# A change to a kernel

A Trainium2 kernel in Tile. Each change is traced through the code before it is run; then its result is given, and at the end why.

## The inputs

From the reference program:

~~~python
D_MODEL = 1024
BATCH = 1
SEQ = 2048
DEPTH = 2
CHUNK = 64
HEAD_DIM = 64
D_MIX = D_MODEL
A_WIDTH = D_MIX // 4
R_WIDTH = 3 * D_MIX // 8
F_WIDTH = 3 * D_MIX // 8
A_GROUPS = A_WIDTH // HEAD_DIM
R_HEADS = R_WIDTH // HEAD_DIM
F_HEADS = F_WIDTH // HEAD_DIM
A_BLOCK = 128
Q_BLOCK = 128
ROPE_THETA = 10000.0
EPS = 1e-6
A_COLS = 3 * A_WIDTH
R_COLS = 4 * R_WIDTH
F_COLS = 4 * F_WIDTH + F_HEADS
D_IN = A_COLS + R_COLS + F_COLS
kernel_name = "hybrid_gmlp_retention_fox_block"
_drawn_inputs = setup_inputs
def setup_inputs(seed: int = 0) -> dict:
    key = jax.random.key(seed)
    ks = jax.random.split(key, 9)
    f32 = jnp.float32
    x = jax.random.normal(ks[0], (BATCH, SEQ, D_MODEL), f32)
    pre_gain = 1.0 + 0.02 * jax.random.normal(ks[1], (DEPTH, D_MODEL), f32)
    post_gain = 1.0 + 0.02 * jax.random.normal(ks[2], (DEPTH, D_MODEL), f32)
    w_in = jax.random.normal(ks[3], (DEPTH, D_MODEL, D_IN), f32) * (D_MODEL ** -0.5)
    b_forget = 3.0 + 0.5 * jax.random.normal(ks[4], (DEPTH, F_HEADS), f32)
    a_norm_gain = 1.0 + 0.02 * jax.random.normal(ks[5], (DEPTH, A_GROUPS, HEAD_DIM), f32)
    a_spatial_w = jax.random.normal(ks[6], (DEPTH, A_GROUPS, A_BLOCK, A_BLOCK), f32) * (A_BLOCK ** -0.5)
    a_spatial_b = 1.0 + 0.02 * jax.random.normal(ks[7], (DEPTH, A_GROUPS, A_BLOCK), f32)
    w_out = jax.random.normal(ks[8], (DEPTH, D_MIX, D_MODEL), f32) * (D_MIX ** -0.5)
    return {"x": x, "pre_gain": pre_gain, "post_gain": post_gain, "w_in": w_in,
            "b_forget": b_forget, "a_norm_gain": a_norm_gain, "a_spatial_w": a_spatial_w,
            "a_spatial_b": a_spatial_b, "w_out": w_out}
def setup_inputs(seed=0):
    import zlib
    import numpy as np
    out = dict(_drawn_inputs(seed))
    spreads = {}
    factors = {}
    for name, (base, spread) in spreads.items():
        noise = np.random.default_rng([zlib.crc32(name.encode()), seed]).standard_normal(out[name].shape)
        drawn = base * np.exp(spread * noise) if base else spread * noise
        out[name] = __import__('jax').numpy.asarray(drawn.astype(out[name].dtype))
    for name, factor in factors.items():
        out[name] = (out[name] * factor).astype(out[name].dtype)
    return out
~~~

## The kernel

This version passes the check below.

~~~python
from contextlib import ExitStack
import numpy as np
import concourse.bass as bass
import concourse.tile as tile
from concourse import mybir
from concourse._compat import with_exitstack
from concourse.masks import make_identity
F32 = mybir.dt.float32
F32R = mybir.dt.float32r
AF = mybir.ActivationFunctionType
ALU = mybir.AluOpType
AX = mybir.AxisListType
PSUM = bass.MemoryType.PSUM
DRAM = bass.MemoryType.DRAM
P = 128
SEQ = 2048
DM = 1024
NT = SEQ // P
KT = DM // P
HD = 64
NSB = 4
EPS = 1e-6
BIG = 1e30
NU = 50
LEAD = 20
class Background:
    def __init__(self):
        self.active = []
    def add(self, gen):
        try:
            next(gen)
            self.active.append(gen)
        except StopIteration:
            pass
    def tick(self):
        for gen in list(self.active):
            try:
                next(gen)
            except StopIteration:
                self.active.remove(gen)
    def drain(self):
        while self.active:
            self.tick()
def wait(n):
    for _ in range(n):
        yield
@with_exitstack
def trunk(ctx, tc, a, out):
    nc = tc.nc
    mm = nc.tensor.matmul
    depth = a["w_in"].shape[0]
    const = ctx.enter_context(tc.tile_pool(name="const", bufs=1))
    dram = ctx.enter_context(tc.tile_pool(name="dram", bufs=1, space=DRAM))
    ps = ctx.enter_context(tc.tile_pool(name="ps", bufs=8, space=PSUM))
    big = ctx.enter_context(tc.tile_pool(name="big", bufs=4))
    tp = ctx.enter_context(tc.tile_pool(name="tp", bufs=2))
    up = ctx.enter_context(tc.tile_pool(name="up", bufs=NU))
    ctx.enter_context(tc.manual_schedule())
    bg = Background()
    def U(name, dt=F32):
        return up.tile([P, 512], dt, name=name, tag="u")
    def bank(name):
        return ps.tile([P, 512], F32, name=name, tag="b")
    def big_tile(name, dt=F32):
        return big.tile([P, KT, 512], dt, name=name, tag="big")
    def small(name, shape, bufs=4):
        return tp.tile(shape, F32, name=name, tag=name, bufs=bufs)
    def heads(ap):
        return ap.rearrange("p (h d) -> p h d", d=HD)
    ident = const.tile([P, P], F32, name="ident")
    make_identity(nc, ident)
    mhalf = const.tile([P, 2], F32, name="mhalf")
    nc.vector.memset(mhalf, -0.5)
    def load_const(name, shape, src):
        t = const.tile(shape, F32, name=name)
        nc.gpsimd.dma_start(out=t, in_=src)
        return t
    def bcast(src, n, tag, bufs=1):
        t = const.tile([P, n], F32, name=tag, tag=tag, bufs=bufs)
        nc.gpsimd.dma_start(out=t, in_=src.partition_broadcast(P))
        return t
    def load_x(src):
        xs = []
        for g in range(2):
            x = U("x")
            nc.sync.dma_start(out=x, in_=src[:, g * 512:(g + 1) * 512])
            xs.append(x)
        return xs
    def rstd_from(ss):
        rs = small("rs", [P, 1])
        nc.gpsimd.tensor_tensor(out=rs, in0=ss[:, 0:1], in1=ss[:, 1:2], op=ALU.add)
        nc.gpsimd.tensor_scalar(out=rs, in0=rs, scalar1=1.0 / DM, scalar2=EPS, op0=ALU.mult, op1=ALU.add)
        nc.gpsimd.tensor_tensor(out=rs, in0=rs, in1=mhalf[:, 0:1], op=ALU.pow)
        return rs
    def sum_squares(halves):
        ss = small("ss", [P, 2])
        for g in range(2):
            sq = U("sq")
            nc.scalar.activation(out=sq, in_=halves[g], func=AF.Square, accum_out=ss[:, g:g + 1])
        return ss
    def norm(xs, gain, hT, t, lag):
        rs = rstd_from(sum_squares(xs))
        hs = []
        for g in range(2):
            h = U("h")
            nc.vector.scalar_tensor_tensor(out=h, in0=xs[g], scalar=rs, in1=gain[:, g * 512:(g + 1) * 512],
                                           op0=ALU.mult, op1=ALU.mult)
            hs.append(h)
        yield from wait(lag)
        for g in range(2):
            pt = bank("pt")
            for k in range(4):
                c = slice(k * P, (k + 1) * P)
                nc.tensor.transpose(pt[:, c], hs[g][:, c], ident)
            nc.scalar.copy(out=hT[t // 4][:, 4 * g:4 * g + 4, (t % 4) * P:(t % 4 + 1) * P],
                           in_=pt.rearrange("p (k c) -> p k c", c=P))
            if g == 0 and lag:
                yield
    def split(src, view=None, on_pool=False):
        H = U("H", F32R)
        L = U("L", F32R)
        n = 1
        for s_ in src.shape[1:]:
            n *= s_
        v = lambda t: t[:, :n] if len(src.shape) == 2 else t[:, :n].rearrange("p (k c) -> p k c", c=src.shape[2])
        nc.scalar.copy(out=v(H), in_=src)
        eng = nc.gpsimd if on_pool else nc.vector
        eng.tensor_tensor(out=v(L), in0=src, in1=v(H), op=ALU.subtract)
        return H, L
    def weight_gen(pieces, dst, order=None):
        pend = []
        for k in range(KT + 1):
            if k < KT:
                f = U("wf")
                off = 0
                for src, w in pieces:
                    ap = src[k]
                    o_ = f[:, off:off + w]
                    if len(ap.shape) == 3:
                        o_ = o_.rearrange("p (c e) -> p c e", c=ap.shape[1])
                    nc.sync.dma_start(out=o_, in_=ap)
                    off += w
                pend.append(f[:, :off])
            if k > 0:
                dst.append(split(pend[k - 1], on_pool=True))
            yield
    def in_proj(l, hT, w0, first_tiles):
        w_in = a["w_in"][l].rearrange("(k p) e -> k p e", p=P)
        rz = w_in[:, :, 768:2304].rearrange("k p (c e) -> k p c e", c=4)
        az = w_in[:, :, 0:768].rearrange("k p (c e) -> k p c e", c=3)
        chunks = [("q", [(w_in[:, :, 2304:2688], 384)]), ("k", [(w_in[:, :, 2688:3072], 384)]),
                  ("v", [(w_in[:, :, 3072:3456], 384), (w_in[:, :, 3840:3846], 6)]),
                  ("g", [(w_in[:, :, 3456:3840], 384)])]
        chunks += [(("r", m), [(rz[:, :, :, m * P:(m + 1) * P], 512)]) for m in range(3)]
        chunks += [(("a", m), [(az[:, :, :, m * P:(m + 1) * P], 384)]) for m in range(2)]
        W = [w0] + [[] for _ in chunks[1:]]
        qk = [[dram.tile([2, 2, HD, SEQ], F32, name=f"qk{l}{w}{m}") for m in range(3)] for w in range(2)]
        vscr = dram.tile([SEQ, 6, P], F32, name=f"vscr{l}")
        cscr = dram.tile([6, SEQ], F32, name=f"cscr{l}")
        gscr = [dram.tile([512, 384], F32, name=f"gscr{l}{s}") for s in range(NSB)]
        y = [dram.tile([512, DM], F32, name=f"y{l}{s}") for s in range(NSB)]
        lg = const.tile([P, 6, NT], F32, name="lg", tag="lg")
        bf = bcast(a["b_forget"][l], 6, "bf")
        qbds = tp.tile([P, 2, 2, P], F32, name="qbds", tag="qbds", bufs=1)
        nc.gpsimd.memset(qbds, 0.0)
        def qk_post(which, m, b, z):
            zH = U("zH", F32R)
            zL = U("zL", F32R)
            if which == 0:
                nc.scalar.activation(out=zH, in_=z, func=AF.Copy, scale=-0.125)
                nc.vector.scalar_tensor_tensor(out=zL, in0=z, scalar=-0.125, in1=zH, op0=ALU.mult, op1=ALU.subtract)
            else:
                nc.scalar.copy(out=zH, in_=z)
                nc.vector.tensor_tensor(out=zL, in0=z, in1=zH, op=ALU.subtract)
            for e in range(2):
                for i, zz in enumerate((zH, zL)):
                    nc.sync.dma_start(out=qk[which][m][e, i, :, b * 512:(b + 1) * 512],
                                      in_=zz[e * HD:(e + 1) * HD, :].bitcast(F32))
        hs = None
        for which in range(2):
            for b in range(4):
                if hs is None:
                    hs = [split(hT[b][:, k]) for k in range(KT)]
                nxt = []
                wg = None
                for m in range(3):
                    z = bank("z")
                    c = slice(m * P, (m + 1) * P)
                    if m == 2 and b == 3:
                        wg = weight_gen(chunks[which + 1][1], W[which + 1])
                        next(wg)
                    for k in range(KT):
                        wH, wL = W[which][k]
                        H, L = hs[k]
                        mm(z, lhsT=wH[:, c], rhs=H, start=(k == 0), stop=False)
                        mm(z, lhsT=wH[:, c], rhs=L, start=False, stop=False)
                        mm(z, lhsT=wL[:, c], rhs=H, start=False, stop=(k == KT - 1))
                        if m == 2 and (which, b) != (1, 3):
                            nxt.append(split(hT[(b + 1) % 4][:, k]))
                        if wg:
                            next(wg)
                        bg.tick()
                    if m == 0 and which == 0 and first_tiles and b < 3:
                        first_tiles(b + 1)
                    qk_post(which, m, b, z)
                hs = nxt
        def v_post(t, z):
            vv = tp.tile([P, 6, 2, HD], F32R, name="vv", tag="w3")
            zv = heads(z[:, 0:384])
            nc.scalar.copy(out=vv[:, :, 0], in_=zv)
            nc.vector.tensor_tensor(out=vv[:, :, 1], in0=zv, in1=vv[:, :, 0], op=ALU.subtract)
            nc.vector.tensor_tensor(out=lg[:, :, t], in0=z[:, 384:390], in1=bf, op=ALU.add)
            nc.sync.dma_start(out=vscr[t * P:(t + 1) * P].rearrange("p h d -> p (h d)"),
                              in_=vv.rearrange("p h i d -> p (h i d)").bitcast(F32))
            if t == NT - 1:
                yield from cum_forget()
            yield
        def cum_forget():
            lgf = lg.rearrange("p h t -> p (h t)")
            e1 = tp.tile([P, 96], F32, name="e1", tag="at")
            nc.scalar.activation(out=e1, in_=lgf, func=AF.Abs)
            nc.scalar.activation(out=e1, in_=e1, func=AF.Exp, scale=-1.0)
            nc.scalar.activation(out=e1, in_=e1, func=AF.Ln, bias=1.0)
            nc.vector.scalar_tensor_tensor(out=lgf, in0=lgf, scalar=0.0, in1=e1, op0=ALU.min, op1=ALU.subtract)
            yield from wait(16)
            pt = bank("ct")
            nc.tensor.transpose(pt[:96, :P], lgf, ident)
            lt = tp.tile([96, P], F32, name="lt", tag="at")
            nc.scalar.copy(out=lt, in_=pt[:96, :P])
            cs = tp.tile([96, P], F32, name="cs", tag="kT")
            nc.vector.tensor_tensor_scan(out=cs, data0=lt, data1=lt, initial=0.0, op0=ALU.add, op1=ALU.bypass)
            yield from wait(4)
            pt = bank("ct2")
            mm(pt[:96, 0:1], lhsT=tri, rhs=cs[:, P - 1:P])
            off = small("off", [96, 1], bufs=1)
            nc.scalar.copy(out=off, in_=pt[:96, 0:1])
            nc.vector.tensor_scalar(out=cs, in0=cs, scalar1=off, scalar2=None, op0=ALU.add)
            nc.sync.dma_start(out=cscr.rearrange("h (t p) -> (h t) p", p=P), in_=cs)
        def g_post(t, z):
            th = U("th")
            nc.scalar.activation(out=th[:, :384], in_=z[:, :384], func=AF.Tanh, scale=0.5)
            nc.vector.scalar_tensor_tensor(out=th[:, :384], in0=th[:, :384], scalar=1.0, in1=z[:, :384],
                                           op0=ALU.add, op1=ALU.mult)
            nc.sync.dma_start(out=gscr[t // 4][(t % 4) * P:(t % 4 + 1) * P, :], in_=th[:, :384])
            yield
        state = {}
        def r_post(m, t, z):
            if t == 0:
                state["s"] = tp.tile([P, P], F32, name="sbd", tag="sbd")
                nc.gpsimd.memset(state["s"], 0.0)
            sbd = state["s"]
            zc = z[:, 0:256].rearrange("p (c d) -> p c d", d=32)
            zs = z[:, 0:256].rearrange("p (c s d) -> p c s d", s=2, d=32)
            w3 = tp.tile([P, 3, 256], F32, name="w3", tag="w3")
            t1, t2, rot = w3[:, 0], w3[:, 1], w3[:, 2]
            t2s = t2.rearrange("p (c s d) -> p c s d", s=2, d=32)
            bc = lambda tab, n: tab[:, t].unsqueeze(1).to_broadcast([P, n, 32])
            nc.vector.tensor_tensor(out=t1.rearrange("p (c d) -> p c d", d=32), in0=zc, in1=bc(cos, 8), op=ALU.mult)
            nc.vector.tensor_tensor(out=t2s[:, :, 0], in0=zs[:, :, 1], in1=bc(nsin, 4), op=ALU.mult)
            nc.vector.tensor_tensor(out=t2s[:, :, 1], in0=zs[:, :, 0], in1=bc(sin, 4), op=ALU.mult)
            nc.gpsimd.tensor_tensor(out=rot, in0=t1, in1=t2, op=ALU.add)
            v = tp.tile([P, P], F32, name="v", tag="v")
            nc.scalar.copy(out=v, in_=z[:, 256:384])
            th = tp.tile([P, P], F32, name="rth", tag="rth")
            nc.scalar.activation(out=th, in_=z[:, 384:512], func=AF.Tanh, scale=0.5)
            g = tp.tile([P, P], F32, name="rg", tag="rg")
            nc.vector.scalar_tensor_tensor(out=g, in0=th, scalar=1.0, in1=z[:, 384:512], op0=ALU.add, op1=ALU.mult)
            kd = tp.tile([P, P], F32, name="kd", tag="kd")
            nc.gpsimd.tensor_tensor(out=heads(kd), in0=heads(rot[:, 128:256]),
                                    in1=kdec[:, 2 * m:2 * m + 2].unsqueeze(2).to_broadcast([P, 2, HD]), op=ALU.mult)
            yield from wait(4)
            pt = bank("pt")
            nc.tensor.transpose(pt[:, 0:P], rot[:, 0:P], ident)
            nc.tensor.transpose(pt[:, P:2 * P], rot[:, P:2 * P], ident)
            kT = tp.tile([P, P], F32, name="kT", tag="kT")
            nc.scalar.copy(out=kT, in_=pt[:, P:2 * P])
            qbd = qbds[:, t % 2]
            nc.scalar.copy(out=qbd[0:HD, 0], in_=pt[0:HD, 0:P])
            nc.scalar.copy(out=qbd[HD:P, 1], in_=pt[HD:P, 0:P])
            qd = tp.tile([P, P], F32, name="qd", tag="qd")
            nc.vector.tensor_tensor(out=qd, in0=pt[:, 0:P], in1=qdec[:, m], op=ALU.mult)
            yield from wait(2)
            sc = bank("sc")
            mm(sc[:, 0:256], lhsT=kT, rhs=qbd.rearrange("p h i -> p (h i)"))
            at = tp.tile([P, 2, P], F32, name="at", tag="at")
            nc.vector.tensor_tensor(out=at, in0=sc[:, 0:256].rearrange("p (h i) -> p h i", i=P),
                                    in1=dmat[:, 2 * m:2 * m + 2], op=ALU.mult)
            o = bank("o")
            mm(o[:, 0:P], lhsT=qd, rhs=sbd, start=True, stop=False)
            if t < NT - 1:
                kv = bank("kv")
                mm(kv[:, 0:P], lhsT=kd, rhs=v)
            yield from wait(2)
            mm(o[:, 0:HD], lhsT=at[:, 0], rhs=v[:, 0:HD], start=False, stop=False)
            mm(o[:, HD:P], lhsT=at[:, 1], rhs=v[:, HD:P], start=False, stop=True)
            if t < NT - 1:
                for e in range(2):
                    r = slice(e * HD, (e + 1) * HD)
                    nc.vector.scalar_tensor_tensor(out=sbd[r, r], in0=sbd[r, r], scalar=sdec[r, m:m + 1],
                                                   in1=kv[r, r], op0=ALU.mult, op1=ALU.add)
            yield
            mv = small("mv", [P, 2, 2])
            for e in range(2):
                bs = small("bs", [P, 6])
                nc.vector.bn_stats(out=bs, in_=o[:, e * HD:(e + 1) * HD])
                nc.vector.bn_aggr(out=mv[:, e], in_=bs)
            hr = small("hr", [P, 2])
            nc.gpsimd.tensor_scalar(out=hr, in0=mv[:, :, 1], scalar1=4.0, scalar2=4.0 * EPS, op0=ALU.mult, op1=ALU.add)
            nc.gpsimd.tensor_tensor(out=hr, in0=hr, in1=mhalf, op=ALU.pow)
            yield from wait(2)
            yr = tp.tile([P, P], F32, name="yr", tag="yr")
            for e in range(2):
                c = slice(e * HD, (e + 1) * HD)
                nc.vector.tensor_scalar(out=yr[:, c], in0=o[:, c], scalar1=mv[:, e, 0:1], scalar2=hr[:, e:e + 1],
                                        op0=ALU.subtract, op1=ALU.mult)
            nc.gpsimd.tensor_tensor(out=yr, in0=yr, in1=g, op=ALU.mult)
            yield
            nc.sync.dma_start(out=y[t // 4][(t % 4) * P:(t % 4 + 1) * P, 256 + m * P:256 + (m + 1) * P], in_=yr)
        def a_setup():
            wsT = const.tile([P, 4, P], F32, name="wsT", tag="wsT")
            wsl = U("wsl")
            nc.sync.dma_start(out=wsl.rearrange("p (g j) -> p g j", g=4), in_=a["a_spatial_w"][l].rearrange("g i j -> i g j"))
            bs2 = const.tile([P, 4], F32, name="bs2", tag="bs2")
            nc.sync.dma_start(out=bs2, in_=a["a_spatial_b"][l].rearrange("g i -> i g"))
            state["ag"] = bcast(a["a_norm_gain"][l].rearrange("g d -> (g d)"), 256, "ag")
            state["ws"] = wsT, bs2
            yield from wait(8)
            pt = bank("pt")
            for gi in range(4):
                c = slice(gi * P, (gi + 1) * P)
                nc.tensor.transpose(pt[:, c], wsl[:, c], ident)
            nc.scalar.activation(out=wsT.rearrange("p g i -> p (g i)"), in_=pt, func=AF.Copy, scale=0.5)
            for gi in range(4):
                nc.gpsimd.memset(wsT[64:128, gi, 0:64], 0.0)
            nc.gpsimd.tensor_scalar(out=bs2, in0=bs2, scalar1=0.5, scalar2=None, op0=ALU.mult)
        def a_post(m, t, z):
            s, r = divmod(t, 4)
            if r == 0:
                state["vn"], state["ug"] = U("vn"), U("ug")
            v4 = lambda x: x.rearrange("p (e r d) -> p e r d", e=2, r=4)
            vn, ug = v4(state["vn"]), v4(state["ug"])
            uv = tp.tile([P, 256], F32, name="uv", tag="at")
            nc.scalar.activation(out=uv, in_=z[:, 0:256], func=AF.Gelu_apprx_tanh)
            th = tp.tile([P, P], F32, name="rth", tag="rth")
            nc.scalar.activation(out=th, in_=z[:, 256:384], func=AF.Tanh, scale=0.5)
            g = tp.tile([P, P], F32, name="rg", tag="rg")
            nc.vector.scalar_tensor_tensor(out=g, in0=th, scalar=1.0, in1=z[:, 256:384], op0=ALU.add, op1=ALU.mult)
            nc.gpsimd.tensor_tensor(out=ug[:, :, r], in0=heads(uv[:, 0:P]), in1=heads(g), op=ALU.mult)
            mv = small("mv", [P, 2, 2])
            for e in range(2):
                bs = small("bs", [P, 6])
                nc.vector.bn_stats(out=bs, in_=uv[:, P + e * HD:P + (e + 1) * HD])
                nc.vector.bn_aggr(out=mv[:, e], in_=bs)
            hr = small("hr", [P, 2])
            nc.gpsimd.tensor_scalar(out=hr, in0=mv[:, :, 1], scalar1=EPS, scalar2=None, op0=ALU.add)
            nc.gpsimd.tensor_tensor(out=hr, in0=hr, in1=mhalf, op=ALU.pow)
            yield from wait(3)
            for e in range(2):
                nc.vector.tensor_scalar(out=vn[:, e, r], in0=uv[:, P + e * HD:P + (e + 1) * HD],
                                        scalar1=mv[:, e, 0:1], scalar2=hr[:, e:e + 1],
                                        op0=ALU.subtract, op1=ALU.mult)
            nc.gpsimd.tensor_tensor(out=vn[:, :, r], in0=vn[:, :, r], in1=heads(state["ag"][:, m * P:(m + 1) * P]), op=ALU.mult)
            if r < 3:
                return
            yield from wait(3)
            wsT, bs2 = state["ws"]
            sc = bank("sc")
            for e in range(2):
                mm(sc[:, e * 256:(e + 1) * 256], lhsT=wsT[:, 2 * m + e], rhs=vn[:, e].rearrange("p r d -> p (r d)"))
            yield
            ya = U("ya")
            for e in range(2):
                nc.vector.scalar_tensor_tensor(
                    out=ya.rearrange("p (r e d) -> p r e d", r=4, e=2)[:, :, e],
                    in0=sc[:, e * 256:(e + 1) * 256].rearrange("p (r d) -> p r d", d=HD),
                    scalar=bs2[:, 2 * m + e:2 * m + e + 1], in1=ug[:, e], op0=ALU.add, op1=ALU.mult)
            nc.sync.dma_start(out=y[s][:, m * P:(m + 1) * P].rearrange("(r p) c -> p r c", p=P),
                              in_=ya.rearrange("p (r c) -> p r c", r=4))
        def token_split(t):
            return [split(hT[t // 4][:, 4 * g:4 * g + 4, (t % 4) * P:(t % 4 + 1) * P]) for g in range(2)]
        loads = FoxLoads(l, qk, vscr, cscr)
        fx = None
        cur = token_split(0)
        for ci in range(2, len(chunks)):
            kind, pieces = chunks[ci]
            n = sum(w for _, w in pieces)
            wg = weight_gen(chunks[ci + 1][1], W[ci + 1]) if ci + 1 < len(chunks) else None
            last = ci == len(chunks) - 1
            if kind == ("a", 0):
                bg.add(a_setup())
            for t in range(NT):
                if wg and t >= 3:
                    next(wg, None)
                nxt = None
                z = bank("z")
                for k in range(KT):
                    H, L = cur[k // 4]
                    wH, wL = W[ci][k]
                    c = slice((k % 4) * P, (k % 4 + 1) * P)
                    mm(z[:, :n], lhsT=H[:, c], rhs=wH[:, :n], start=(k == 0), stop=False)
                    mm(z[:, :n], lhsT=H[:, c], rhs=wL[:, :n], start=False, stop=False)
                    mm(z[:, :n], lhsT=L[:, c], rhs=wH[:, :n], start=False, stop=(k == KT - 1))
                    if k == 0 and not (last and t == NT - 1):
                        nxt = token_split((t + 1) % NT)
                    bg.tick()
                    if fx and k % 2 == 1:
                        fx.s_step()
                cur = nxt
                if kind == "v":
                    bg.add(v_post(t, z))
                elif kind == "g":
                    bg.add(g_post(t, z))
                elif kind[0] == "r":
                    bg.add(r_post(kind[1], t, z))
                else:
                    bg.add(a_post(kind[1], t, z))
                if last:
                    if t == 5:
                        loads.kv(0)
                    if t == 9:
                        loads.q(0)
                        loads.c(0)
                    if t == 11:
                        fx = Fox(loads, gscr, y)
        bg.drain()
        return fx, y
    class FoxLoads:
        def __init__(self, l, qk, vscr, cscr):
            self.qk, self.vscr, self.cscr = qk, vscr, cscr
            self.K, self.V, self.Q, self.C = {}, {}, {}, {}
        def kv(self, h):
            if h >= 6:
                return
            m, e = divmod(h, 2)
            t = big_tile("kv", F32R)
            K = t[:, 0:4].rearrange("p c n -> p (c n)")
            V = t[:, 4:8].rearrange("p c (b d) -> p (c b) d", d=P)
            nc.gpsimd.dma_start(out=K, in_=self.qk[1][m][e].rearrange("i d t -> (i d) t"))
            nc.gpsimd.dma_start(out=V, in_=self.vscr[:, h].rearrange("(t p) d -> p t d", p=P))
            self.K[h], self.V[h] = K, V
        def q(self, h):
            if h >= 6:
                return
            m, e = divmod(h, 2)
            t = big_tile("q", F32R)
            Q = [t[:, 4 * i:4 * i + 4].rearrange("p c n -> p (c n)") for i in range(2)]
            for i in range(2):
                for d in range(2):
                    nc.gpsimd.dma_start(out=Q[i][d * HD:(d + 1) * HD], in_=self.qk[0][m][e, i])
            self.Q[h] = Q
        def c(self, h):
            if h >= 6:
                return
            self.C[h] = []
            for b in range(4):
                t = U("cbc")
                nc.sync.dma_start(out=t, in_=self.cscr[h, b * 512:(b + 1) * 512].partition_broadcast(P))
                self.C[h].append(t)
    class Fox:
        def __init__(self, loads, gscr, y):
            self.ld, self.gscr, self.y = loads, gscr, y
            self.S = [(h, s, r, c) for h in range(6) for s in range(NSB) for r in range(4) for c in range(s + 1)]
            self.V = [(h, s, j) for h in range(6) for s in range(NSB) for j in range(4 * s + 4)]
            self.si = 0
            self.vi = 0
            self.ti = 0
            self.rows = {}
            self.den = {}
            self.rd = {}
            self.T = {}
            self.o2 = {}
        def s_step(self):
            if self.si >= len(self.S):
                return
            h, s, r, c = self.S[self.si]
            self.si += 1
            K, Q, C = self.ld.K[h], self.ld.Q[h], self.ld.C[h]
            n = 512 if c < s else (r + 1) * P
            qc = slice((4 * s + r) * P, (4 * s + r + 1) * P)
            kc = slice(c * 512, c * 512 + n)
            if c == 0:
                if r == 0:
                    self.den[h, s] = small("den", [P, 4, 4], bufs=6)
                self.prev = 3e38
                cbd = U("cbd")
                nd = (r + 1) * P
                nc.gpsimd.affine_select(out=cbd[:, :nd], in_=C[s][:, :nd], pattern=[[-1, nd]],
                                        compare_op=ALU.is_ge, fill=BIG, base=r * P, channel_multiplier=1)
                self.cbd = cbd
            S = bank("S")
            mm(S[:, :n], lhsT=Q[0][:, qc], rhs=K[:, kc], start=True, stop=False)
            mm(S[:, :n], lhsT=Q[1][:, qc], rhs=K[:, kc], start=False, stop=True)
            row = U("row")
            mn = small("mn", [P, 1], bufs=12)
            nc.vector.tensor_tensor_reduce(out=row[:, :n], in0=S[:, :n], in1=(C[c] if c < s else self.cbd)[:, :n],
                                           scale=1.0, scalar=self.prev, op0=ALU.add, op1=ALU.min, accum_out=mn)
            self.prev = mn
            self.rows[h, s, r, c] = row
            if c == s:
                for cc in range(s + 1):
                    w = 512 if cc < s else n
                    rw = self.rows[h, s, r, cc]
                    nc.scalar.activation(out=rw[:, :w], in_=rw[:, :w], func=AF.Exp, scale=-1.0, bias=mn,
                                         accum_out=self.den[h, s][:, r, cc:cc + 1])
        def t_step(self):
            if self.ti >= len(self.V):
                return
            h, s, j = self.V[self.ti]
            r0 = max(0, j - 4 * s)
            c0 = r0 * P
            T = bank("T")
            for r in range(r0, 4):
                nc.tensor.transpose(T[:, r * P:(r + 1) * P], self.rows[h, s, r, j // 4][:, (j % 4) * P:(j % 4 + 1) * P], ident)
            PH = U("PH", F32R)
            PL = U("PL", F32R)
            nc.scalar.copy(out=PH[:, c0:], in_=T[:, c0:])
            nc.vector.tensor_tensor(out=PL[:, c0:], in0=T[:, c0:], in1=PH[:, c0:], op=ALU.subtract)
            self.T[self.ti] = PH, PL
            self.ti += 1
        def v_step(self):
            h, s, j = self.V[self.vi]
            m, e = divmod(h, 2)
            PH, PL = self.T.pop(self.vi)
            c0 = max(0, j - 4 * s) * P
            if j == 0:
                self.acc = bank("acc")
            V = self.ld.V[h]
            mm(self.acc[:, c0:], lhsT=V[:, j], rhs=PH[:, c0:], start=(j == 0), stop=False)
            mm(self.acc[:, c0:], lhsT=V[:, j], rhs=PL[:, c0:], start=False, stop=(j == 4 * s + 3))
            self.vi += 1
            if j == 4 * s + 3:
                bg.add(self.finish(h, s, self.acc))
        def finish(self, h, s, acc):
            m, e = divmod(h, 2)
            if e == 0:
                self.o2[s] = U("o2")
            o2 = self.o2[s]
            lo = tp.tile([HD, 512], F32, name="lo", tag="w3")
            nc.scalar.copy(out=lo, in_=acc[HD:P, :])
            nc.vector.tensor_tensor(out=o2[e * HD:(e + 1) * HD], in0=acc[0:HD, :], in1=lo, op=ALU.add)
            if e == 0:
                self.rd[s] = small("rd", [P, 2, 4], bufs=6)
            rd = self.rd[s]
            den = self.den.pop((h, s))
            nc.vector.tensor_reduce(out=rd[:, e], in_=den[:, :, 0:s + 1], op=ALU.add, axis=AX.X)
            if e == 0:
                return
            nc.gpsimd.tensor_scalar(out=rd, in0=rd, scalar1=2.0, scalar2=None, op0=ALU.mult)
            g = U("g")
            nc.sync.dma_start(out=g.rearrange("p (r c) -> p r c", c=P),
                              in_=self.gscr[s][:, m * P:(m + 1) * P].rearrange("(r p) c -> p r c", p=P))
            yield
            yield
            nc.vector.reciprocal(out=rd, in_=rd)
            T = bank("oT")
            for r in range(4):
                nc.tensor.transpose(T[:, r * P:(r + 1) * P], o2[:, r * P:(r + 1) * P], ident)
            yield
            yf = U("yf")
            for r in range(4):
                for d in range(2):
                    c = slice(r * P + d * HD, r * P + (d + 1) * HD)
                    nc.vector.scalar_tensor_tensor(out=yf[:, c], in0=T[:, c], scalar=rd[:, d, r:r + 1], in1=g[:, c],
                                                   op0=ALU.mult, op1=ALU.mult)
                if r == 1:
                    yield
            nc.sync.dma_start(out=self.y[s][:, 640 + m * P:640 + (m + 1) * P].rearrange("(r p) c -> p r c", p=P),
                              in_=yf.rearrange("p (r c) -> p r c", c=P))
    def fox(fx):
        ld = fx.ld
        while fx.si < LEAD:
            fx.s_step()
        ld.kv(1)
        ld.q(1)
        ld.c(1)
        fx.t_step()
        fx.t_step()
        for i, (h, s, j) in enumerate(fx.V):
            fx.s_step()
            fx.t_step()
            fx.v_step()
            bg.tick()
            if s == 0 and j == 3 and h > 0:
                ld.kv(h + 1)
                ld.q(h + 1)
                ld.c(h + 1)
            yield i
    def out_weights(l, dst):
        w = a["w_out"][l].rearrange("(k p) e -> k p e", p=P)
        pend = []
        for k in range(2 * KT + 1):
            if k < 2 * KT:
                f = U("wf")
                nc.sync.dma_start(out=f, in_=w[k // 2][:, (k % 2) * 512:(k % 2 + 1) * 512])
                pend.append(f)
            if k > 0:
                dst.append(split(pend[k - 1], on_pool=True))
            yield
    def out_proj(l, y, W, x_src, x_dst, hT, pg, next_w):
        post = bcast(a["post_gain"][l], DM, "gain", 2)
        def load_y(t):
            ys = []
            for g in range(2):
                yt = U("y")
                nc.sync.dma_start(out=yt, in_=y[t // 4][(t % 4) * P:(t % 4 + 1) * P, g * 512:(g + 1) * 512])
                ys.append(yt)
            return ys
        def y_T(ys, g):
            T = bank("yT")
            for k in range(4):
                c = slice(k * P, (k + 1) * P)
                nc.tensor.transpose(T[:, c], ys[g][:, c], ident)
            return split(T)
        def o_post(t, oo):
            xs = load_x(x_src(t))
            rs = rstd_from(sum_squares(oo))
            yield
            xo = []
            for g in range(2):
                o = U("o")
                nc.vector.scalar_tensor_tensor(out=o, in0=oo[g], scalar=rs, in1=post[:, g * 512:(g + 1) * 512],
                                               op0=ALU.mult, op1=ALU.mult)
                nc.vector.tensor_tensor(out=o, in0=o, in1=xs[g], op=ALU.add)
                nc.sync.dma_start(out=x_dst(t)[:, g * 512:(g + 1) * 512], in_=o)
                xo.append(o)
            if hT is not None:
                yield
                yield from norm(xo, pg, hT, t, 8)
        ys = load_y(0)
        cur = [y_T(ys, g) for g in range(2)]
        ys = load_y(1)
        wg = None
        for t in range(NT):
            oo = [bank("oo") for _ in range(2)]
            nxt = []
            if t == NT - 1 and next_w:
                wg = weight_gen(*next_w)
                next(wg)
            for k in range(KT):
                H, L = cur[k // 4]
                c = slice((k % 4) * P, (k % 4 + 1) * P)
                w = W[2 * k], W[2 * k + 1]
                for x, i, first, last in ((H, 0, True, False), (H, 1, False, False), (L, 0, False, True)):
                    for g in range(2):
                        mm(oo[g], lhsT=x[:, c], rhs=w[g][i], start=(k == 0 and first), stop=(k == KT - 1 and last))
                if t + 1 < NT and k in (3, 4):
                    nxt.append(y_T(ys, k - 3))
                    if k == 4 and t + 2 < NT:
                        ys = load_y(t + 2)
                if wg:
                    next(wg)
                bg.tick()
            cur = nxt
            bg.add(o_post(t, oo))
    x_src = lambda t: a["x"][t * P:(t + 1) * P, :]
    pg = bcast(a["pre_gain"][0], DM, "gain", 2)
    hT = [big_tile(f"hT{b}") for b in range(4)]
    W0 = []
    first_w = [(a["w_in"][0].rearrange("(k p) e -> k p e", p=P)[:, :, 2304:2688], 384)]
    def first_tiles(b):
        for t in range(4 * b, 4 * b + 4):
            for _ in norm(load_x(x_src(t)), pg, hT, t, 0):
                pass
    first_tiles(0)
    for _ in weight_gen(first_w, W0):
        pass
    cos = load_const("cos", [P, NT, 32], a["cos"].rearrange("(t p) d -> p t d", p=P))
    sin = load_const("sin", [P, NT, 32], a["sin"].rearrange("(t p) d -> p t d", p=P))
    nsin = const.tile([P, NT, 32], F32, name="nsin")
    nc.gpsimd.tensor_scalar(out=nsin, in0=sin, scalar1=-1.0, scalar2=None, op0=ALU.mult)
    dmat = load_const("dmat", [P, 6, P], a["dmat"].rearrange("h j i -> j h i"))
    qdec = load_const("qdec", [P, 3, P], a["qdec"].rearrange("m p i -> p m i"))
    kdec = load_const("kdec", [P, 6], a["kdec"])
    sdec = load_const("sdec", [P, 3], a["sdec"])
    tri = load_const("tri", [96, 96], a["tri"])
    for l in range(depth):
        fx, y = in_proj(l, hT, W0, first_tiles if l == 0 else None)
        W = []
        og = out_weights(l, W)
        for i in fox(fx):
            if i >= len(fx.V) - 18:
                next(og, None)
        for _ in og:
            pass
        bg.drain()
        if l < depth - 1:
            x1 = [dram.tile([P, DM], F32, name=f"x{l}{t}") for t in range(NT)]
            hT = [big_tile(f"hT{b}") for b in range(4)]
            pg = bcast(a["pre_gain"][l + 1], DM, "gain", 2)
            W0 = []
            nw = [(a["w_in"][l + 1].rearrange("(k p) e -> k p e", p=P)[:, :, 2304:2688], 384)]
            out_proj(l, y, W, x_src, lambda t: x1[t], hT, pg, (nw, W0))
            x_src = lambda t, x1=x1: x1[t]
        else:
            out_proj(l, y, W, x_src, lambda t: out[t * P:(t + 1) * P, :], None, None, None)
            bg.drain()
def tables():
    f = np.float32
    half = 32
    inv = f(10000.0) ** (-np.arange(half, dtype=f) / f(half))
    ang = np.arange(SEQ, dtype=f)[:, None] * inv[None, :]
    lg = np.log(1.0 - np.exp2(-5.0 - np.arange(6)))
    i = np.arange(P)
    allowed = (i[:, None] // 64) <= (i[None, :] // 64)
    dmat = np.exp(lg[:, None, None] * np.abs(i[:, None] - i[None, :])) * allowed * 0.125
    qd = np.exp(lg[:, None] * (i + 1.0)) * 0.125
    qdec = np.repeat(qd[:, None, :], HD, axis=1).reshape(3, P, P)
    kdec = np.exp(lg[None, :] * (P - 1.0 - i)[:, None])
    sdec = np.repeat(np.exp(lg * P).reshape(3, 2).T, HD, axis=0)
    c = np.arange(96)
    tri = (c[:, None] // NT == c[None, :] // NT) & (c[:, None] < c[None, :])
    t = dict(cos=np.cos(ang), sin=np.sin(ang), dmat=dmat, qdec=qdec, kdec=kdec, sdec=sdec, tri=tri)
    return {k: np.ascontiguousarray(v, dtype=f) for k, v in t.items()}
def kernel(**inputs):
    import concourse.bacc as bacc
    from concourse.bass_utils import run_bass_kernel_spmd
    arrays = {k: np.ascontiguousarray(v) for k, v in inputs.items()}
    b, s, d = arrays["x"].shape
    arrays["x"] = arrays["x"].reshape(s, d)
    arrays.update(tables())
    nc = bacc.Bacc("TRN2", target_bir_lowering=False, num_devices=1)
    a = {k: nc.dram_tensor(k, v.shape, mybir.dt.from_np(v.dtype), kind="ExternalInput").ap()
         for k, v in arrays.items()}
    out = nc.dram_tensor("out", (s, d), F32, kind="ExternalOutput").ap()
    with tile.TileContext(nc) as tc:
        trunk(tc, a, out)
    r = run_bass_kernel_spmd(nc, [arrays], core_ids=[0])
    return np.asarray(r.results[0]["out"]).reshape(b, s, d)
~~~

## The check

Each version is built for the chip and then run in the instruction-level simulator with its race detector on. The run must end, and the outputs must be finite and agree with the reference within bounds. A version can fail by a data race, a semaphore race, a deadlock, NaN or inf, wrong values, a read of memory that it has not written, or a refusal by the build. The simulator fills memory that was never written with NaN and refuses most reads of bytes that still belong to an earlier tile. Tile gives a tile its slot at its first write; tiles of one tag take their slots in the order in which the code first writes them, while other ready work may be reordered; a deadlock over slots is found when the kernel is built.

## Change 1, to the kernel above

~~~diff
--- before.py
+++ after.py
@@ -22,7 +22,8 @@
 EPS = 1e-6
 BIG = 1e30
 NU = 50
-LEAD = 20
+LEAD = 25
+TLEAD = 3
 class Background:
     def __init__(self):
         self.active = []
@@ -51,7 +52,7 @@
     depth = a["w_in"].shape[0]
     const = ctx.enter_context(tc.tile_pool(name="const", bufs=1))
     dram = ctx.enter_context(tc.tile_pool(name="dram", bufs=1, space=DRAM))
-    ps = ctx.enter_context(tc.tile_pool(name="ps", bufs=8, space=PSUM))
+    ps = ctx.enter_context(tc.tile_pool(name="ps", bufs=1, space=PSUM))
     big = ctx.enter_context(tc.tile_pool(name="big", bufs=4))
     tp = ctx.enter_context(tc.tile_pool(name="tp", bufs=2))
     up = ctx.enter_context(tc.tile_pool(name="up", bufs=NU))
@@ -59,8 +60,9 @@
     bg = Background()
     def U(name, dt=F32):
         return up.tile([P, 512], dt, name=name, tag="u")
-    def bank(name):
-        return ps.tile([P, 512], F32, name=name, tag="b")
+    BANKS = {"A": 2, "B": 2, "C": 1, "D": 2, "E": 1}
+    def bank(name, tag):
+        return ps.tile([P, 512], F32, name=name, tag=tag, bufs=BANKS[tag])
     def big_tile(name, dt=F32):
         return big.tile([P, KT, 512], dt, name=name, tag="big")
     def small(name, shape, bufs=4):
@@ -108,7 +110,7 @@
             hs.append(h)
         yield from wait(lag)
         for g in range(2):
-            pt = bank("pt")
+            pt = bank("pt", "CE"[g])
             for k in range(4):
                 c = slice(k * P, (k + 1) * P)
                 nc.tensor.transpose(pt[:, c], hs[g][:, c], ident)
@@ -184,12 +186,14 @@
                 nxt = []
                 wg = None
                 for m in range(3):
-                    z = bank("z")
+                    z = bank("z", "A")
                     c = slice(m * P, (m + 1) * P)
-                    if m == 2 and b == 3:
+                    if m == 0 and b == 3:
                         wg = weight_gen(chunks[which + 1][1], W[which + 1])
                         next(wg)
                     for k in range(KT):
+                        if which == 0 and first_tiles and b < 3 and m < 2 and k % 4 == 0:
+                            first_tiles(b + 1, 2 * m + k // 4)
                         wH, wL = W[which][k]
                         H, L = hs[k]
                         mm(z, lhsT=wH[:, c], rhs=H, start=(k == 0), stop=False)
@@ -197,11 +201,9 @@
                         mm(z, lhsT=wL[:, c], rhs=H, start=False, stop=(k == KT - 1))
                         if m == 2 and (which, b) != (1, 3):
                             nxt.append(split(hT[(b + 1) % 4][:, k]))
-                        if wg:
-                            next(wg)
+                        if wg and (m == 2 or (k % 4 == 3 and len(W[which + 1]) < 4)):
+                            next(wg, None)
                         bg.tick()
-                    if m == 0 and which == 0 and first_tiles and b < 3:
-                        first_tiles(b + 1)
                     qk_post(which, m, b, z)
                 hs = nxt
         def v_post(t, z):
@@ -223,14 +225,14 @@
             nc.scalar.activation(out=e1, in_=e1, func=AF.Ln, bias=1.0)
             nc.vector.scalar_tensor_tensor(out=lgf, in0=lgf, scalar=0.0, in1=e1, op0=ALU.min, op1=ALU.subtract)
             yield from wait(16)
-            pt = bank("ct")
+            pt = bank("ct", "E")
             nc.tensor.transpose(pt[:96, :P], lgf, ident)
             lt = tp.tile([96, P], F32, name="lt", tag="at")
             nc.scalar.copy(out=lt, in_=pt[:96, :P])
             cs = tp.tile([96, P], F32, name="cs", tag="kT")
             nc.vector.tensor_tensor_scan(out=cs, data0=lt, data1=lt, initial=0.0, op0=ALU.add, op1=ALU.bypass)
             yield from wait(4)
-            pt = bank("ct2")
+            pt = bank("ct2", "E")
             mm(pt[:96, 0:1], lhsT=tri, rhs=cs[:, P - 1:P])
             off = small("off", [96, 1], bufs=1)
             nc.scalar.copy(out=off, in_=pt[:96, 0:1])
@@ -269,7 +271,7 @@
             nc.gpsimd.tensor_tensor(out=heads(kd), in0=heads(rot[:, 128:256]),
                                     in1=kdec[:, 2 * m:2 * m + 2].unsqueeze(2).to_broadcast([P, 2, HD]), op=ALU.mult)
             yield from wait(4)
-            pt = bank("pt")
+            pt = bank("pt", "B")
             nc.tensor.transpose(pt[:, 0:P], rot[:, 0:P], ident)
             nc.tensor.transpose(pt[:, P:2 * P], rot[:, P:2 * P], ident)
             kT = tp.tile([P, P], F32, name="kT", tag="kT")
@@ -280,15 +282,15 @@
             qd = tp.tile([P, P], F32, name="qd", tag="qd")
             nc.vector.tensor_tensor(out=qd, in0=pt[:, 0:P], in1=qdec[:, m], op=ALU.mult)
             yield from wait(2)
-            sc = bank("sc")
+            sc = bank("sc", "C")
             mm(sc[:, 0:256], lhsT=kT, rhs=qbd.rearrange("p h i -> p (h i)"))
             at = tp.tile([P, 2, P], F32, name="at", tag="at")
             nc.vector.tensor_tensor(out=at, in0=sc[:, 0:256].rearrange("p (h i) -> p h i", i=P),
                                     in1=dmat[:, 2 * m:2 * m + 2], op=ALU.mult)
-            o = bank("o")
+            o = bank("o", "D")
             mm(o[:, 0:P], lhsT=qd, rhs=sbd, start=True, stop=False)
             if t < NT - 1:
-                kv = bank("kv")
+                kv = bank("kv", "E")
                 mm(kv[:, 0:P], lhsT=kd, rhs=v)
             yield from wait(2)
             mm(o[:, 0:HD], lhsT=at[:, 0], rhs=v[:, 0:HD], start=False, stop=False)
@@ -325,7 +327,7 @@
             state["ag"] = bcast(a["a_norm_gain"][l].rearrange("g d -> (g d)"), 256, "ag")
             state["ws"] = wsT, bs2
             yield from wait(8)
-            pt = bank("pt")
+            pt = bank("pt", "B")
             for gi in range(4):
                 c = slice(gi * P, (gi + 1) * P)
                 nc.tensor.transpose(pt[:, c], wsl[:, c], ident)
@@ -364,7 +366,7 @@
                 return
             yield from wait(3)
             wsT, bs2 = state["ws"]
-            sc = bank("sc")
+            sc = bank("sc", "C")
             for e in range(2):
                 mm(sc[:, e * 256:(e + 1) * 256], lhsT=wsT[:, 2 * m + e], rhs=vn[:, e].rearrange("p r d -> p (r d)"))
             yield
@@ -392,7 +394,7 @@
                 if wg and t >= 3:
                     next(wg, None)
                 nxt = None
-                z = bank("z")
+                z = bank("z", "A")
                 for k in range(KT):
                     H, L = cur[k // 4]
                     wH, wL = W[ci][k]
@@ -405,6 +407,7 @@
                     bg.tick()
                     if fx and k % 2 == 1:
                         fx.s_step()
+                        fx.e_step()
                 cur = nxt
                 if kind == "v":
                     bg.add(v_post(t, z))
@@ -415,12 +418,12 @@
                 else:
                     bg.add(a_post(kind[1], t, z))
                 if last:
-                    if t == 5:
+                    if t == 4:
                         loads.kv(0)
-                    if t == 9:
+                    if t == 8:
                         loads.q(0)
                         loads.c(0)
-                    if t == 11:
+                    if t == 12:
                         fx = Fox(loads, gscr, y)
         bg.drain()
         return fx, y
@@ -465,6 +468,7 @@
             self.vi = 0
             self.ti = 0
             self.rows = {}
+            self.exps = []
             self.den = {}
             self.rd = {}
             self.T = {}
@@ -487,7 +491,7 @@
                 nc.gpsimd.affine_select(out=cbd[:, :nd], in_=C[s][:, :nd], pattern=[[-1, nd]],
                                         compare_op=ALU.is_ge, fill=BIG, base=r * P, channel_multiplier=1)
                 self.cbd = cbd
-            S = bank("S")
+            S = bank("S", "A")
             mm(S[:, :n], lhsT=Q[0][:, qc], rhs=K[:, kc], start=True, stop=False)
             mm(S[:, :n], lhsT=Q[1][:, qc], rhs=K[:, kc], start=False, stop=True)
             row = U("row")
@@ -499,16 +503,18 @@
             if c == s:
                 for cc in range(s + 1):
                     w = 512 if cc < s else n
-                    rw = self.rows[h, s, r, cc]
-                    nc.scalar.activation(out=rw[:, :w], in_=rw[:, :w], func=AF.Exp, scale=-1.0, bias=mn,
-                                         accum_out=self.den[h, s][:, r, cc:cc + 1])
+                    self.exps.append((self.rows[h, s, r, cc][:, :w], mn, self.den[h, s][:, r, cc:cc + 1]))
+        def e_step(self):
+            if self.exps:
+                row, mn, den = self.exps.pop(0)
+                nc.scalar.activation(out=row, in_=row, func=AF.Exp, scale=-1.0, bias=mn, accum_out=den)
         def t_step(self):
             if self.ti >= len(self.V):
                 return
             h, s, j = self.V[self.ti]
             r0 = max(0, j - 4 * s)
             c0 = r0 * P
-            T = bank("T")
+            T = bank("T", "BBC"[self.ti % 3])
             for r in range(r0, 4):
                 nc.tensor.transpose(T[:, r * P:(r + 1) * P], self.rows[h, s, r, j // 4][:, (j % 4) * P:(j % 4 + 1) * P], ident)
             PH = U("PH", F32R)
@@ -523,7 +529,7 @@
             PH, PL = self.T.pop(self.vi)
             c0 = max(0, j - 4 * s) * P
             if j == 0:
-                self.acc = bank("acc")
+                self.acc = bank("acc", "D")
             V = self.ld.V[h]
             mm(self.acc[:, c0:], lhsT=V[:, j], rhs=PH[:, c0:], start=(j == 0), stop=False)
             mm(self.acc[:, c0:], lhsT=V[:, j], rhs=PL[:, c0:], start=False, stop=(j == 4 * s + 3))
@@ -552,7 +558,7 @@
             yield
             yield
             nc.vector.reciprocal(out=rd, in_=rd)
-            T = bank("oT")
+            T = bank("oT", "E")
             for r in range(4):
                 nc.tensor.transpose(T[:, r * P:(r + 1) * P], o2[:, r * P:(r + 1) * P], ident)
             yield
@@ -568,17 +574,23 @@
                               in_=yf.rearrange("p (r c) -> p r c", c=P))
     def fox(fx):
         ld = fx.ld
-        while fx.si < LEAD:
+        while fx.si < 10:
             fx.s_step()
+        while fx.exps:
+            fx.e_step()
         ld.kv(1)
         ld.q(1)
         ld.c(1)
-        fx.t_step()
-        fx.t_step()
+        for _ in range(TLEAD):
+            fx.t_step()
         for i, (h, s, j) in enumerate(fx.V):
-            fx.s_step()
+            for _ in range(1 if fx.si >= i + LEAD else 2):
+                fx.s_step()
             fx.t_step()
             fx.v_step()
+            fx.e_step()
+            if fx.si < len(fx.S) and len(fx.exps) > 4:
+                fx.e_step()
             bg.tick()
             if s == 0 and j == 3 and h > 0:
                 ld.kv(h + 1)
@@ -606,7 +618,7 @@
                 ys.append(yt)
             return ys
         def y_T(ys, g):
-            T = bank("yT")
+            T = bank("yT", "B")
             for k in range(4):
                 c = slice(k * P, (k + 1) * P)
                 nc.tensor.transpose(T[:, c], ys[g][:, c], ident)
@@ -631,7 +643,7 @@
         ys = load_y(1)
         wg = None
         for t in range(NT):
-            oo = [bank("oo") for _ in range(2)]
+            oo = [bank("oo", "AD"[t % 2]) for _ in range(2)]
             nxt = []
             if t == NT - 1 and next_w:
                 wg = weight_gen(*next_w)
@@ -657,10 +669,14 @@
     hT = [big_tile(f"hT{b}") for b in range(4)]
     W0 = []
     first_w = [(a["w_in"][0].rearrange("(k p) e -> k p e", p=P)[:, :, 2304:2688], 384)]
-    def first_tiles(b):
-        for t in range(4 * b, 4 * b + 4):
-            for _ in norm(load_x(x_src(t)), pg, hT, t, 0):
-                pass
+    def first_tiles(b, i=None):
+        for t in range(4 * b, 4 * b + 4) if i is None else [4 * b + i]:
+            gen = norm(load_x(x_src(t)), pg, hT, t, 0 if b == 0 else 6)
+            if b == 0:
+                for _ in gen:
+                    pass
+            else:
+                bg.add(gen)
     first_tiles(0)
     for _ in weight_gen(first_w, W0):
         pass
~~~

### Trace

1. The hunks, in order.
 - `LEAD` goes from 20 to 25, and `TLEAD = 3` is new.
 - PSUM pool: `bufs=1`, with tags A2, B2, C1, D2, E1 through `BANKS`. Every `bank(...)` call gains a tag.
 - `norm`: `pt` takes C for g=0 and E for g=1.
 - q/k loop: `weight_gen` starts at `m == 0` of b=3 and is stepped on a new condition. `first_tiles(b + 1, 2 * m + k // 4)` replaces the single call after m=0.
 - Last chunk: `e_step` follows `s_step`. `kv(0)`, `q(0)`, `c(0)` and `Fox` move to t=4, 8, 8 and 12.
 - `Fox`: the Exp goes into the list `exps` and is emitted by `e_step`.
 - `t_step`: T takes banks B, B, C in turn.
 - `fox()`: new lead-in and new stepping.
 - `out_proj`: `oo` takes A or D by the parity of t, and `yT` takes B.
 - `first_tiles`: for b > 0 it adds a `norm` generator with lag 6 to `bg` instead of running it to the end.

2. PSUM size. 2+2+1+2+1 = 8 tiles of [P, 512] fp32, each 2 KiB per partition. The Trainium skill's PSUM page gives 8 banks of 2 KiB, so the sum fits exactly. `BANKS[tag]` is defined for every tag used.

3. Deferred Exp: can `t_step` transpose a row before its Exp is emitted? `Fox` is made after t=12, so t=13, 14 and 15 give 3·4 = 12 s-steps, and `while fx.si < 10` adds none. `while fx.exps` drains, so 12 Exps are done. In the loop si is 14+2i after iteration i up to i=12, then i+26.
 - By hand, the Exp count after i=1, 4, 5, 7, 8 is 13, 17, 19, 22, 24.
 - Block s=2 (rows 12–23) is first transposed at ti=12, i=9. It needs row index 21, so 22 Exps, and 24 are done.
 - Block s=3 starts at ti=24, i=21, and needs 37. That count is reached at i=15.
 - In steady state the queue holds at most about 7 entries. Entering a block at base B, completed groups reach at least B+20, while at most B+13 Exps are needed.
 - Tail: si=240 at i=214, with at most 7 pending and one pop per iteration, so at least 239 are done by i=220. The last block (B=224) needs 237 at i=221.
 The Exps stay ahead, and `finish` reads `den` later still.

4. Slots of tag "u" in `fox`, 50 available. At i=40h+4 for h=1 and 3, at most: 26 rows (si=i+26, less the i rows released), 8 PH/PL (four pairs), 1 cbd, 8 C tiles, 4 o2, 1 g. The total is at most 48, so program order never needs a 51st slot there.

5. Big slots. `kv(0)` after t=4 takes the slot of hT[0]. The last read of hT[0] is token 3's split, emitted at t=2. `q(0)` after t=8 takes the slot of hT[1], whose token 7 was split at t=6. Both loads come after the readers.

6. Moved weight loads. At b=3 the creation step plus k=3 and k=7 of m=0 and m=1 make four pairs. In m=2 the last four pairs come at k=0..3, then `next(wg, None)` is harmless. "u" at m=2, k=0 holds about 14+14+2+10+2 plus four zH/zL = 46. `W[which + 1]` has eight pairs before its first use.

7. Moved writer of hT, for l=0. In the version before, `first_tiles(b + 1)` ran each `norm` to its end straight after m=0, so all of hT[b+1] was written before the splits in m=2. Now four generators are added: (m,k) = (0,0), (0,4), (1,0), (1,4) for i = 0, 1, 2, 3. The question is whether i=3 has finished before this line in m=2:
 `nxt.append(split(hT[(b + 1) % 4][:, k]))`

8. Ticks for i=3, lag 6. `bg.add` calls `next(gen)`, which emits the statistics and the two h tiles, then stops at the first yield of `wait(6)`. `bg.tick()` stands at the bottom of each k trip:
 - m=1, k=4, 5, 6, 7: yields 2, 3, 4, 5.
 - m=2, k=0: yield 6.
 - m=2, k=1: the wait ends. The g=0 transposes are emitted, with the copy into `hT[t // 4][:, 0:4, 384:512]`. Then `if g == 0 and lag: yield`.
 - m=2, k=2: the g=1 half is written.

9. Against the reads. Within a k trip the split comes before `bg.tick()`. At m=2, k=0 the split reads `hT[1][:, 0]`, all 512 columns. Columns 384–511 belong to tile t=7 (i=3), and their copy is emitted only at k=1's tick. At m=2, k=1 the split reads `hT[1][:, 1]`, again before that tick. From k=2 on, the g=0 chunks are present, and the g=1 chunks (k=4 and up) are written at k=2's tick.
 So two chunks are read too early. For comparison, i=2 is added at m=1, k=0. Its sixth and seventh ticks are k=5 and k=6 of m=1, both before m=2. Only the fourth tile is late.

10. Could a dependency repair this? Tile derives order from accesses as the code emits them. A read emitted before its write becomes write-after-read: the later copy waits for the split, not the reverse. No other line writes `hT[1][:, 0:2, 384:512]` earlier. `first_tiles(0)` writes hT[0] only, and `hT[1]` is one of the first four "big" tiles in a pool of four, so its slot had no earlier occupant. The bytes are unwritten. The same happens for b=1 and b=2 with hT[2] and hT[3].

11. Consequence. `nc.scalar.copy(out=v(H), in_=src)` for chunk 0 reads 128 never-written columns on all partitions, and the subtraction giving L reads them again. If the read were let through, the NaN fill would enter H and L and then the q product for b=1. The unwritten read comes before any such product.

12. Remaining places. `oo` takes two A tiles on even t and two D tiles on odd t, within two slots each. In `norm`, C and E are freed by their copies. `e_step` keeps the operands of the earlier Exp, so it adds no new operand form.

13. Weighing. Exp order, slots and banks close. Steps 8–10 give a read-before-write that is certain on every schedule and arises in the first q block. The forecast is a read of memory never written; NaN on the way would be its follow-on.

Verdict before the run: it reads memory that it has not written, or goes out of bounds (chance of passing: 3 in 100).

### Result

The version read memory that it had not written, or went out of bounds.

~~~text
RuntimeError: Attempt to read data for sbuf tensor hT1_84 (id: 10) accessed memory that's partially uninitialized
~~~

## Trying a fix

Steps 8 to 10 found this: hT1_84 in the message is the tile `hT[1]`, and the part split before its copy is columns 384–511 of chunks 0 and 1. The lag of 6 exceeds the four ticks left after i=3 is added; a lag of 4 supplies the write in time.

~~~diff
--- before.py
+++ after.py
@@ -672,5 +672,5 @@
     def first_tiles(b, i=None):
         for t in range(4 * b, 4 * b + 4) if i is None else [4 * b + i]:
-            gen = norm(load_x(x_src(t)), pg, hT, t, 0 if b == 0 else 6)
+            gen = norm(load_x(x_src(t)), pg, hT, t, 0 if b == 0 else 4)
             if b == 0:
                 for _ in gen:
~~~

The tick at m=1, k=7 now emits chunks 0 to 3 of the fourth tile, and the tick at m=2, k=0 emits chunks 4 to 7, first read at k=4. Each generator holds C and E only until its copies, so banks are not short, and shorter waits hold fewer "u" tiles. The remaining risk is a fault hidden in `fox`, where up to 48 of 50 "u" slots are in use and the Exp is deferred. Chance of passing: 88 in 100.

The patched version passed the check.

The run confirms the order for all three q blocks that use the lag, and the whole check passed; it was not run on a chip. The read refused is that of chunk 0, the first; chunk 1 would have been the next read too early. The patch cures the fault: each copy is now emitted before its split, and 4 is the largest lag that does so at these add points. It gives up two ticks of slack on every deferred tile, though only the fourth was late. Adding the fourth tile two k trips sooner and keeping the lag of 6 would, by the same count, also write it in time (not run).

## Why change 1 failed

The deciding rule is that Tile orders accesses as the code emits them: a read emitted ahead of its write can only make that write wait. Before the change these lines were protected because each `norm` ran to its end straight after m=0.

A chip would be harmed as well: it would split stale bytes into q for tokens 896 to 1023, and likewise for the fourth tile of the next two blocks (not run).

The trace in hindsight. The forecast was right. Step 8 decided it, with step 9 placing the split before the tick inside each k trip. Both recount, and so do the Exp counts of step 3: 13, 17, 19, 22 and 24.

The patched version keeps the PSUM tags, the deferred Exp and the moved loads, so its pass settles those doubts as far as the checker goes. No second fault appeared.

To carry over. When work that ran to its end is handed to a generator advanced by ticks, count the ticks from each add to the first reader of that generator's output, the yield spent by the add included, and note whether the reader stands before or after the tick in its trip.
